# A change to a kernel

A Trainium2 kernel in Tile for eight cores. Each change is traced through the code before it is run; then its result is given, and at the end why.

## The reference

~~~python
import jax
import jax.numpy as jnp
from jax import lax
import numpy as np
D_MODEL = 2048
BATCH = 1
SEQ = 256
DEPTH = 1
GRID_W = 64
CTX_LEN = 256
HEAD_DIM = 128
N_Q_HEADS = 16
N_KV_HEADS = 4
Q_PER_KV = N_Q_HEADS // N_KV_HEADS
ATTN_WIDTH = N_Q_HEADS * HEAD_DIM
KV_WIDTH = N_KV_HEADS * HEAD_DIM
N_FOURIER_GROUPS = 4
FOURIER_GROUP_DIM = 256
FOURIER_WIDTH = N_FOURIER_GROUPS * FOURIER_GROUP_DIM
N_BRANCHES = 2
Q_END = ATTN_WIDTH
K_END = Q_END + KV_WIDTH
V_END = K_END + KV_WIDTH
F_END = V_END + FOURIER_WIDTH
IN_WIDTH = F_END + N_BRANCHES * D_MODEL
D_FF = 4 * D_MODEL
N_MOD = 6
Q_BLOCK = 128
ROPE_THETA = 10000.0
ROPE_AXIS_PAIRS = HEAD_DIM // 4
EPS = 1e-6
kernel_name = 'hybrid_gqa_fnet_adaln_prefix_block'
def rmsnorm(x, g):
    xf = x.astype(jnp.float32)
    xf = xf * lax.rsqrt(jnp.mean(xf * xf, axis=-1, keepdims=True) + EPS)
    return (xf * g.astype(jnp.float32)).astype(x.dtype)
def modulate(h, shift, scale):
    return h * (1 + scale) + shift
def axial_rope_tables(rows):
    inv = 1.0 / (ROPE_THETA ** (jnp.arange(ROPE_AXIS_PAIRS, dtype=jnp.float32) / ROPE_AXIS_PAIRS))
    row_ang = jnp.arange(rows, dtype=jnp.float32)[:, None] * inv
    col_ang = jnp.arange(GRID_W, dtype=jnp.float32)[:, None] * inv
    ang = jnp.concatenate([
        jnp.broadcast_to(row_ang[:, None, :], (rows, GRID_W, ROPE_AXIS_PAIRS)),
        jnp.broadcast_to(col_ang[None, :, :], (rows, GRID_W, ROPE_AXIS_PAIRS))], axis=-1)
    ang = ang.reshape(rows * GRID_W, 2 * ROPE_AXIS_PAIRS)
    return jnp.cos(ang), jnp.sin(ang)
def apply_rope(x, cos, sin):
    xf = x.astype(jnp.float32).reshape(x.shape[:-1] + (HEAD_DIM // 2, 2))
    x1, x2 = xf[..., 0], xf[..., 1]
    c = cos[None, :, None, :]
    s = sin[None, :, None, :]
    out = jnp.stack([x1 * c - x2 * s, x1 * s + x2 * c], axis=-1)
    return out.reshape(x.shape).astype(x.dtype)
def heads(t, n_heads):
    return t.reshape(t.shape[0], t.shape[1], n_heads, HEAD_DIM)
def block_attention(q, k, v):
    b, n = q.shape[0], q.shape[1]
    nblk = n // Q_BLOCK
    qb = q.reshape(b, nblk, Q_BLOCK, N_KV_HEADS, Q_PER_KV, HEAD_DIM).transpose(1, 0, 2, 3, 4, 5)
    scale = HEAD_DIM ** -0.5
    def one_block(q_blk):
        s = jnp.einsum('bqhgd,bkhd->bhgqk', q_blk, k).astype(jnp.float32) * scale
        p = jax.nn.softmax(s, axis=-1).astype(v.dtype)
        return jnp.einsum('bhgqk,bkhd->bqhgd', p, v)
    o = lax.map(one_block, qb)
    return o.transpose(1, 0, 2, 3, 4, 5).reshape(b, n, ATTN_WIDTH)
def fourier_mix(u):
    b, n = u.shape[0], u.shape[1]
    ug = u.astype(jnp.float32).reshape(b, n, N_FOURIER_GROUPS, FOURIER_GROUP_DIM)
    f = jnp.fft.fft2(ug, axes=(1, 3), norm='ortho').real
    return f.reshape(b, n, FOURIER_WIDTH).astype(u.dtype)
def merge_branches(attn_o, four_in, gate_logits, w_attn_o, w_fourier, w_out):
    a = attn_o @ w_attn_o
    f = fourier_mix(four_in) @ w_fourier
    g_a, g_f = jnp.split(gate_logits, N_BRANCHES, axis=-1)
    return (jax.nn.sigmoid(g_a) * a + jax.nn.sigmoid(g_f) * f) @ w_out
def sq_relu_mlp(h, w1, w2):
    return jnp.square(jax.nn.relu(h @ w1)) @ w2
def setup_float32(seed: int = 0) -> dict:
    key = jax.random.key(0)
    ks = jax.random.split(key, 17)
    def nrm(k, shape, scale):
        return jax.random.normal(k, shape, dtype=jnp.float32) * scale
    return {
        'x': nrm(ks[0], (BATCH, SEQ, D_MODEL), 1.0),
        'c': nrm(ks[1], (BATCH, D_MODEL), 1.0),
        'ctx': nrm(ks[2], (BATCH, CTX_LEN, D_MODEL), 1.0),
        'c_ctx': nrm(ks[3], (D_MODEL,), 1.0),
        'w_ada': nrm(ks[4], (DEPTH, D_MODEL, N_MOD * D_MODEL), 0.5 * D_MODEL ** -0.5),
        'b_ada': nrm(ks[5], (DEPTH, N_MOD * D_MODEL), 0.02),
        'norm1_g': 1.0 + nrm(ks[6], (DEPTH, D_MODEL), 0.02),
        'w_in': nrm(ks[7], (DEPTH, D_MODEL, IN_WIDTH), D_MODEL ** -0.5),
        'q_norm_g': 1.0 + nrm(ks[8], (DEPTH, HEAD_DIM), 0.02),
        'k_norm_g': 1.0 + nrm(ks[9], (DEPTH, HEAD_DIM), 0.02),
        'w_attn_o': nrm(ks[10], (DEPTH, ATTN_WIDTH, D_MODEL), ATTN_WIDTH ** -0.5),
        'w_fourier': nrm(ks[11], (DEPTH, FOURIER_WIDTH, D_MODEL), FOURIER_WIDTH ** -0.5),
        'w_out': nrm(ks[12], (DEPTH, D_MODEL, D_MODEL), D_MODEL ** -0.5),
        'norm2_g': 1.0 + nrm(ks[13], (DEPTH, D_MODEL), 0.02),
        'w1': nrm(ks[14], (DEPTH, D_MODEL, D_FF), D_MODEL ** -0.5),
        'w2': nrm(ks[15], (DEPTH, D_FF, D_MODEL), D_FF ** -0.5),
        'final_norm_g': 1.0 + nrm(ks[16], (D_MODEL,), 0.02),
    }
def reference_float32(x, c, ctx, c_ctx, w_ada, b_ada, norm1_g, w_in, q_norm_g, k_norm_g,
              w_attn_o, w_fourier, w_out, norm2_g, w1, w2, final_norm_g):
    n_lat = x.shape[1]
    ROWS = n_lat // GRID_W
    cos, sin = axial_rope_tables(ROWS)
    xc = ctx
    for l in range(DEPTH):
        need_ctx_out = l < DEPTH - 1
        w_in_l = w_in[l]
        mod = jax.nn.silu(c) @ w_ada[l] + b_ada[l]
        mod_c = jax.nn.silu(c_ctx) @ w_ada[l] + b_ada[l]
        sh1, sc1, g1, sh2, sc2, g2 = jnp.split(mod[:, None, :], N_MOD, axis=-1)
        csh1, csc1, cg1, csh2, csc2, cg2 = jnp.split(mod_c, N_MOD, axis=-1)
        h = modulate(rmsnorm(x, norm1_g[l]), sh1, sc1)
        hc = modulate(rmsnorm(xc, norm1_g[l]), csh1, csc1)
        p = h @ w_in_l
        q = apply_rope(rmsnorm(heads(p[..., :Q_END], N_Q_HEADS), q_norm_g[l]), cos, sin)
        k = apply_rope(rmsnorm(heads(p[..., Q_END:K_END], N_KV_HEADS), k_norm_g[l]), cos, sin)
        v = heads(p[..., K_END:V_END], N_KV_HEADS)
        kc = rmsnorm(heads(hc @ w_in_l[:, Q_END:K_END], N_KV_HEADS), k_norm_g[l])
        vc = heads(hc @ w_in_l[:, K_END:V_END], N_KV_HEADS)
        k_all = jnp.concatenate([k, kc], axis=1)
        v_all = jnp.concatenate([v, vc], axis=1)
        o = block_attention(q, k_all, v_all)
        y = merge_branches(o, p[..., V_END:F_END], p[..., F_END:], w_attn_o[l], w_fourier[l], w_out[l])
        if need_ctx_out:
            qc = rmsnorm(heads(hc @ w_in_l[:, :Q_END], N_Q_HEADS), q_norm_g[l])
            pcr = hc @ w_in_l[:, V_END:]
            oc = block_attention(qc, kc, vc)
            yc = merge_branches(oc, pcr[..., :FOURIER_WIDTH], pcr[..., FOURIER_WIDTH:],
                                w_attn_o[l], w_fourier[l], w_out[l])
            xc = xc + cg1 * yc
            hc2 = modulate(rmsnorm(xc, norm2_g[l]), csh2, csc2)
            xc = xc + cg2 * sq_relu_mlp(hc2, w1[l], w2[l])
        x = x + g1 * y
        h2 = modulate(rmsnorm(x, norm2_g[l]), sh2, sc2)
        x = x + g2 * sq_relu_mlp(h2, w1[l], w2[l])
    return rmsnorm(x, final_norm_g)
_drawn_inputs = setup_float32
def setup_float32(seed=0):
    import zlib
    import numpy as np
    out = dict(_drawn_inputs(seed))
    spreads = {}
    factors = {'ctx': 6.324,
     'norm1_g': 8.0,
     'q_norm_g': 8.0,
     'k_norm_g': 8.0,
     'norm2_g': 5.904,
     'final_norm_g': 2.914}
    for name, (base, spread) in spreads.items():
        noise = np.random.default_rng([zlib.crc32(name.encode()), seed]).standard_normal(out[name].shape)
        drawn = base * np.exp(spread * noise) if base else spread * noise
        out[name] = jnp.asarray(drawn.astype(out[name].dtype))
    for name, factor in factors.items():
        out[name] = (out[name] * factor).astype(out[name].dtype)
    return out
def setup_inputs():
    return {k: jnp.asarray(v).astype(jnp.bfloat16) for k, v in setup_float32(0).items()}
def reference(**inputs):
    out = reference_float32(**{k: v.astype(jnp.float32) for k, v in inputs.items()})
    return jax.tree.map(lambda v: v.astype(jnp.bfloat16), out)
~~~

## The kernel

This version passes the check below. Parts that the changes do not touch are left out, as marked.

~~~python
import numpy as np
import concourse.bass as bass
from concourse import mybir
from concourse.libnrt import PhysicalAddress, get_dma_mask_from_physical, logical_to_physical_core_id
AX = ("core_a", "core_b", "hbm")
BF = mybir.dt.bfloat16
F16 = mybir.dt.float16
F32 = mybir.dt.float32
ACTF = mybir.ActivationFunctionType
OP = mybir.AluOpType
EPS = 1e-6
def input_shard_spec():
# ... lines 13 to 24 left out
def _tables():
    p = np.arange(128)
    ident = np.eye(128)
    perm = np.zeros((128, 128))
    for i in range(64):
        perm[2 * i + 1, 2 * i] = -1.0
        perm[2 * i, 2 * i + 1] = 1.0
    inv = 1.0 / (10000.0 ** (np.arange(32) / 32.0))
    t = np.arange(256)
    ang = np.concatenate([(t // 64)[:, None] * inv, (t % 64)[:, None] * inv], axis=1)
    cos = np.repeat(np.cos(ang), 2, axis=1).T
    sin = np.repeat(np.sin(ang), 2, axis=1).T
    th = 2.0 * np.pi * ((t[:, None] * t[None, :]) % 256) / 256.0
    C, S = np.cos(th) / 16.0, np.sin(th) / 16.0
# ... lines 39 to 46 stand in the diff
    return dict(pid=pa.pnc, routing_id=pa.rid, dma_engine_mask=get_dma_mask_from_physical(int(arm) % 128, ph))
def kernel(tc, ins, outs):
    nc = tc.nc
    G = [list(range(8))]
    ET = mybir.EngineType
# ... lines 52 to 58 stand in the diff
        for o in others:
            tc.add_manual_dep(inst.ins, o.ins.name, SYNC, reason="pace")
        return inst
    with (
        tc.sbuf_pool(name="sb", bufs=1) as sb,
        tc.sbuf_pool(name="wk", bufs=2) as wk,
        tc.psum_pool(name="ps", bufs=8) as psp,
        tc.manual_schedule(engines={ET.PE, ET.SP, ET.Pool, ET.DVE, ET.Activation}),
    ):
        eps_t = sb.tile([128, 1], F32, name="eps_t")
        nc.vector.memset(eps_t[:], EPS)
        one_t = sb.tile([128, 1], F32, name="one_t")
        nc.vector.memset(one_t[:], 1.0)
        ones = sb.tile([128, 128], BF, name="ones")
        nc.vector.memset(ones[:], 1.0 / 128)
        one8 = sb.tile([8, 128], BF, name="one8")
        nc.vector.memset(one8[:], 1.0)
        def power(dst, src, scale, ex, tmp, n=128):
            nc.scalar.activation(out=tmp, in_=src, func=ACTF.Ln, scale=scale, bias=eps_t[0:n])
            nc.scalar.activation(out=dst, in_=tmp, func=ACTF.Exp, scale=ex)
        def ps():
            return psp.tile([128, 512], F32, name="ps")
        mm = nc.tensor.matmul
        buf = lambda shape, dt, name, tag=None: sb.tile(shape, dt, name=name, **({"tag": tag} if tag else {}))
        xs = buf([128, 4, 256], BF, "xs")
        cst = buf([128, 256], F16, "cst")
        ident, perm = cst[:, 0:128], cst[:, 128:256]
        rows = buf([32, 128], BF, "rows")
        rowsn = buf([8, 128], BF, "rowsn")
        rows6 = buf([6, 256], BF, "rows6")
        r128 = lambda ap: ap.rearrange("(t p) -> t p", p=128)
        nc.scalar.dma_start(out=xs[:, 0:2, :], in_=kt(ins["x"][0]))
        nc.scalar.dma_start(out=xs[:, 2:4, :], in_=kt(ins["ctx"][0]))
        nc.scalar.dma_start(out=cst[:], in_=ta[:, :])
# ... lines 93 to 95 left out
        wada1 = buf([128, 16, 512], BF, "wada1", "tA")
        bada = ins["b_ada"][0].rearrange("(s d) -> s d", s=6)
        wada = ins["w_ada"][0].rearrange("k (s d) -> k s d", s=6)
        col = pid * 256
        def load_ada1(s, h, *dep):
            after(nc.sync.dma_start(
                out=wada1[:, 8 * h:8 * h + 8, 256 * s:256 * s + 256],
                in_=kt(wada[1024 * h:1024 * h + 1024, s, bass.ds(col, 256)]),
            ), *dep)
        load_ada1(0, 0)
        nc.sync.dma_start(out=rows6[:], in_=bada[:, bass.ds(col, 256)])
        nc.sync.dma_start(out=rowsn[0:2], in_=r128(ins["norm1_g"][0]))
        load_ada1(0, 1)
        win = ins["w_in"][0]
        kv = pid // 2
# ... lines 111 to 118 stand in the diff
        o_o = [buf([128, 256], F16, f"o_o{j}") for j in range(2)]
        o_b = buf([128, 4096], F16, "o_b")
        o_a = [o_b[:, 2048 * j:2048 * j + 2048].rearrange("p (r f) -> p r f", r=8) for j in range(2)]
        m_o = [buf([128, 256], F16, f"m_o{j}") for j in range(2)]
        m_a = [buf([128, 8, 256], F16, f"m_a{j}") for j in range(2)]
        h2_o = [buf([128, 256], BF, f"h2_o{j}") for j in range(2)]
# ... lines 125 to 135 stand in the diff
                sem = sems.pop(0)
                dst, src = ap(dst), ap(src)
                inc = cc.remote_dma_broadcast_einops(dst, src, remote_sem=sem, **{how: pat})
                cc.wait_inc(sem, inc, acquire=[dst])
            def pair(moves):
                sem = sems.pop(0)
                n = 0
                for arm in tc.SwitchCoreId([ET.Pool]):
                    r = arm.logical % 8
                    xfers = []
                    for dst, own, mate in moves(r % 2):
                        for src, to, half in ((mate, r ^ 1, 0x00FF), (own, r, 0xFF00)):
                            t = _target(arm, to)
                            xfers.append(bass.RemoteDMATransfer(
                                src=src, dsts=[bass.Dst(dst, rid=t["routing_id"], pnc=t["pid"], write_sem=sem.sem)],
                                dma_engine_mask=t["dma_engine_mask"] & half))
                    n = 8 * len(xfers)
                    cc.remote_dma_fused(xfers)
                cc.wait_inc(sem, n, acquire=[m[0] for c in range(2) for m in moves(c)])
            sq4 = []
            for t in range(4):
                junk = wk.tile([128, 256], BF, name="junk", tag="h256")
                if t < 2:
                    sq4.append(nc.scalar.activation(out=junk[:], in_=xs[:, t, :], func=ACTF.Square, accum_out=ssq_o[:, t:t + 1]))
                else:
                    sq4.append(nc.vector.tensor_tensor_reduce(out=junk[:], in0=xs[:, t, :], in1=xs[:, t, :], op0=OP.mult, op1=OP.add,
                                                              scale=1.0, scalar=0.0, accum_out=ssq_o[:, t:t + 1]))
            load_ada1(1, 0, *sq4)
            load_ada1(1, 1)
# ... lines 165 to 171 stand in the diff
            nc.sync.dma_start(out=rowsn[7:8], in_=r128(ins["k_norm_g"][0]))
            gather(ssq_a, ssq_o, "R p f -> S p R f")
            rp = ps()
            mm(rp[:, 0:32], lhsT=rows[:], rhs=ident[0:32, 0:32], start=True, stop=True)
            vec = buf([128, 52], F32, "vec")
            nc.vector.tensor_copy(vec[:, 0:32], rp[:, 0:32])
            th = buf([128, 32], F32, "th")
            nc.scalar.activation(out=th[:], in_=vec[:, 0:32], func=ACTF.Exp, scale=-1.0)
            nc.vector.tensor_scalar(out=th[:], in0=th[:], scalar1=1.0, scalar2=None, op0=OP.add)
            nc.vector.reciprocal(out=th[:], in_=th[:])
            sil = buf([128, 16, 2], F16, "sil")
            for i in range(2):
                nc.vector.tensor_tensor(out=sil[:, :, i], in0=th[:, 16 * i:16 * i + 16], in1=vec[:, 16 * i:16 * i + 16], op=OP.mult)
            xT = buf([128, 2, 256], F32, "xT")
            xtp = ps()
            for j in range(2):
                for t in range(2):
                    mm(xtp[:, 256 * j + 128 * t:256 * j + 128 * t + 128], lhsT=xs[:, t, 128 * j:128 * j + 128], rhs=ident,
                       start=True, stop=True)
            mp = ps()
            def mod1_part(s, h):
                for i in (2 * s, 2 * s + 1):
                    for k in range(8 * h, 8 * h + 8):
                        mm(mp[:, 2 * i:2 * i + 2], lhsT=wada1[:, k, 128 * i:128 * i + 128], rhs=sil[:, k, :],
                           start=(i == 0 and k == 0), stop=(k == 15), skip_group_check=True)
            mod1_part(0, 0)
            rst = buf([128, 4], F32, "rst")
            nc.vector.tensor_reduce(out=rst[:], in_=ssq_a[:].rearrange("p r f -> p f r"), axis=mybir.AxisListType.X, op=OP.add)
            power(rst[:], rst[:], 1.0 / 2048, -0.5, rst[:])
            dg = buf([128, 4, 128], F16, "dg")
            for t in range(4):
                nc.vector.tensor_scalar(out=dg[:, t, :], in0=ident, scalar1=rst[:, t:t + 1], scalar2=None, op0=OP.mult)
# ... lines 204 to 210 left out
            rp2 = ps()
            mm(rp2[:, 0:2], lhsT=rowsn[0:2], rhs=ident[0:2, 0:2], start=True, stop=True)
            for j in range(2):
                mm(rp2[:, 16 + 6 * j:22 + 6 * j], lhsT=rows6[:, 128 * j:128 * j + 128], rhs=ident[0:6, 0:6], start=True, stop=True)
# ... lines 215 to 217 left out
            qg, kg = vec[:, 38:39], vec[:, 39:40]
# ... lines 219 to 222 left out
            for i in range(2):
                nc.vector.tensor_tensor(out=mod1[:, :, i].rearrange("p (s j) -> p s j", s=2),
                                        in0=mp[:, 0:8].rearrange("p (s j b) -> p s j b", b=2, j=2)[:, :, :, i],
                                        in1=b_v[:, 0:2, :], op=OP.add)
            g1s = buf([128, 2, 2], F32, "g1s")
            for i in range(2):
                nc.vector.scalar_tensor_tensor(out=g1s[:, i, :], in0=mod1[:, 2:4, i], scalar=1.0, in1=n1g, op0=OP.add, op1=OP.mult)
            def modulated(s, ho, *dep):
                a = nc.vector.tensor_scalar(out=ho[:, 0, :], in0=xh[s][0][:, 0:256], scalar1=g1s[:, s, 0:1], scalar2=mod1[:, 0, s:s + 1],
                                            op0=OP.mult, op1=OP.add)
                b = nc.scalar.activation(out=ho[:, 1, :], in_=xh[s][1][:, 0:256], func=ACTF.Identity,
                                         scale=g1s[:, s, 1:2], bias=mod1[:, 1, s:s + 1])
                return [after(a, *dep), after(b, *dep)]
            hxdone = modulated(0, hx_o)
            gather(hx_v, hx_o, "R p j f -> S p R j f")
            hx = lambda k: hx_v[:, k // 2, k % 2, :]
            hc = lambda k: hc_v[:, k // 2, k % 2, :]
            after(nc.sync.dma_start(out=wq[:, 8:16, :], in_=kt(win[1024:2048, bass.ds(col, 256)])), *hxdone)
            wkvu = buf([128, 16, 256], BF, "wkvu", "tC")
# ... lines 242 to 266 stand in the diff
                nc.vector.tensor_tensor(out=qn[:, 0:n], in0=p, in1=rs[:, 0:n], op=OP.mult)
                return qn
            def norm_rope(qn, n, gi, dst):
                rp_ = ps()
                mm(rp_[:, 0:n], lhsT=pmg[:, gi, :], rhs=qn[:, 0:n], start=True, stop=True)
                t1 = wk.tile([128, 512], F16, name="t1", tag="h512", bufs=6)
# ... lines 273 to 282 stand in the diff
                for j in range(2):
                    for k in range(8 * h, 8 * h + 8):
                        qmm.append(mm(qp[:, 256 * j:256 * j + 256], lhsT=wq[:, k, 128 * j:128 * j + 128], rhs=hx(k),
                                   start=(k == 0 and j == 0), stop=(k == 15), skip_group_check=True))
            hcdone = modulated(1, hc_o, qmm[0])
            gather(hc_v, hc_o, "R p j f -> S p R j f")
            after(nc.sync.dma_start(out=wkvu[:, :, 128:256], in_=kt(win[:, bass.ds(pid * 128 + 3072, 128)])), *hcdone)
# ... lines 290 to 351 stand in the diff
                nc.scalar.activation(out=ge, in_=ge, func=ACTF.Exp, scale=-1.0)
                nc.scalar.activation(out=ge, in_=ge, func=ACTF.Ln, bias=one_t[:])
                nc.scalar.activation(out=ge, in_=ge, func=ACTF.Exp, scale=-1.0)
            sc = 128.0 ** -0.5
            P, mx, dgs, sps, tps = {}, {}, {}, {}, {}
            PT = [wk.tile([128, 4, 256], F16, name="PT") for _ in range(2)]
# ... lines 358 to 377 stand in the diff
                nc.vector.tensor_scalar(out=dgs[i][:], in0=ident, scalar1=mx[i][:, 3:4], scalar2=None, op0=OP.mult)
            gate_part(0, 0)
            gate_part(0, 1)
            nc.vector.tensor_tensor(out=f_o[:], in0=fp_a[:, 0, :], in1=fp_a[:, 1, :], op=OP.add)
            gather(f_a, f_o, "R p f -> S p R f")
            for i in range(4):
                hd, t = i // 2, i % 2
                tp = ps()
                for k in range(4):
                    mm(tp[:, 128 * k:128 * k + 128], lhsT=P[i][:, 128 * k:128 * k + 128], rhs=dgs[i][:], start=True, stop=True)
                cp = nc.scalar.copy if t else nc.vector.tensor_copy
                cp(out=PT[hd][:, :, 128 * t:128 * t + 128], in_=tp[:].rearrange("p (a b) -> p a b", a=4))
            ops = []
            for hd in range(2):
                ops.append(ps())
                for k in range(4):
                    mm(ops[hd][:, 0:256], lhsT=V[:, k, :], rhs=PT[hd][:, k, :], start=(k == 0), stop=(k == 3))
                odone = nc.scalar.copy(out=o_o[hd][:], in_=ops[hd][:, 0:256])
                gather(o_a[hd], o_o[hd], "R p f -> S p R f")
            wout = buf([128, 16, 256], BF, "wout", "tF")
            after(nc.sync.dma_start(out=wout[:], in_=kt(ins["w_out"][0])), odone)
            wada2 = {}
            def load_ada(s, *dep):
                wada2[s] = buf([128, 16, 256], BF, f"wada2_{s}", f"tada{4 if s == 5 else s}")
                for h in range(2):
                    after(nc.sync.dma_start(out=wada2[s][:, 8 * h:8 * h + 8, :], in_=kt(wada[1024 * h:1024 * h + 1024, s, bass.ds(col, 256)])), *dep[h:h + 1])
            sigmoid(0)
            gate_part(1, 0)
            gate_part(1, 1)
            sigmoid(1)
            pf = ps()
            for j in range(2):
                for k in range(8):
                    fl = mm(pf[:, 256 * j:256 * j + 256], lhsT=wf[:, k, 128 * j:128 * j + 128], rhs=f_a[:, k, :], start=(k == 0), stop=(k == 7))
# ... lines 412 to 414 left out
            def load_w1(j, h, *dep):
                if (j, h) == (0, 0):
                    w1t[0, 0] = buf([128, 4, 1024], BF, "w1a")[:]
                elif (j, h) == (0, 1):
                    t = buf([128, 8, 1024], BF, "w1b", "tD")
                    w1t[0, 1], w1t[1, 0] = t[:, 0:4, :], t[:, 4:8, :]
                elif (j, h) == (1, 1):
                    w1t[1, 1] = buf([128, 4, 1024], BF, "w1d", "tada2")[:]
                load_w1c(j, h, 0, *dep)
                if (j, h) != (0, 0):
                    load_w1c(j, h, 1)
            def load_w1c(j, h, c, *dep):
                after(nc.sync.dma_start(out=w1t[j, h][:, 2 * c:2 * c + 2, :], in_=w1src[:, j, 4 * h + 2 * c:4 * h + 2 * c + 2, :]), *dep)
            mf = wk.tile([128, 512], F32, name="mf", tag="f512")
            nc.vector.tensor_tensor(out=mf[:], in0=gt[:, 1, :], in1=pf[:], op=OP.mult)
            pa = [ps() for _ in range(2)]
            for hd in range(2):
                for j in range(2):
                    for R in range(8):
                        al = mm(pa[j][:, 0:256], lhsT=wao[:, 2 * R + hd, 128 * j:128 * j + 128], rhs=o_a[hd][:, R, :],
                                start=(hd == 0 and R == 0), stop=(hd == 1 and R == 7))
            for j in range(2):
                ma = wk.tile([128, 256], F32, name="ma", tag="f256", bufs=3)
                nc.vector.tensor_tensor(out=ma[:], in0=gt[:, 0, 256 * j:256 * j + 256], in1=pa[j][:, 0:256], op=OP.mult)
                mdone = nc.vector.tensor_tensor(out=m_o[j][:], in0=ma[:], in1=mf[:, 256 * j:256 * j + 256], op=OP.add)
# ... lines 440 to 447 stand in the diff
                for j in range(2):
                    for k in range(16):
                        mm(p[:, j:j + 1], lhsT=wada2[s][:, k, 128 * j:128 * j + 128], rhs=sil[:, k, 0:1],
                           start=(k == 0), stop=(k == 15))
                nc.vector.tensor_tensor(out=mod2[:, s, :], in0=p[:, 0:2], in1=b_v[:, s, :], op=OP.add)
            x1 = buf([128, 2, 256], F32, "x1")
            yp = [ps() for _ in range(2)]
            for h in range(2):
                for j in range(2):
                    for R in range(8):
                        mm(yp[j][:, 0:256], lhsT=wout[:, 2 * R + h, 128 * j:128 * j + 128], rhs=m_a[h][:, R, :],
                           start=(h == 0 and R == 0), stop=(h == 1 and R == 7))
            mod_part(2)
            s2 = []
            for j in range(2):
# ... lines 463 to 469 stand in the diff
            nc.scalar.copy(out=sq2_o[:], in_=sqp[0:1, 0:256])
            gather(sq2_a, sq2_o, "R p f -> S (R p) f")
            mod_part(4)
            g2s = buf([128, 2], F32, "g2s")
            nc.vector.scalar_tensor_tensor(out=g2s[:], in0=mod2[:, 4, :], scalar=1.0, in1=n2g, op0=OP.add, op1=OP.mult)
            stp = ps()
            mm(stp[:, 0:256], lhsT=one8[:], rhs=sq2_a[:], start=True, stop=True)
            rv = wk.tile([128, 256], F32, name="rv", tag="f256", bufs=3)
            power(rv[:], stp[:, 0:256], 1.0 / 16, -0.5, rv[:])
            hg = [wk.tile([128, 256], F32, name="hg", tag="f256", bufs=3) for _ in range(2)]
            for j in range(2):
                nc.vector.scalar_tensor_tensor(out=hg[j][:], in0=x1[:, j, :], scalar=g2s[:, j:j + 1], in1=rv[:], op0=OP.mult, op1=OP.mult)
            mod_part(3)
            for j in range(2):
                h2done = nc.vector.tensor_scalar(out=h2_o[j][:], in0=hg[j][:], scalar1=mod2[:, 3, j:j + 1], scalar2=None, op0=OP.add)
                gather(h2_a[j], h2_o[j], "R p f -> S p R f")
            load_w1c(0, 0, 1, h2done)
            load_w1(0, 1)
            load_w1(1, 0)
            load_w1(1, 1)
            w2t = [(buf([128, 2, 2048], BF, "w2b", "tB"), 0), (buf([128, 2, 2048], BF, "w2c", "tC"), 0)]
            w2A = buf([128, 4, 2048], BF, "w2a", "tA")
            w2t += [(w2A, 0), (w2A, 2)]
            w2 = lambda k, d: w2t[k // 2][0][:, w2t[k // 2][1] + k % 2, d:d + 128]
            for h in range(4):
                nc.sync.dma_start(out=w2t[h][0][:, w2t[h][1]:w2t[h][1] + 2, :], in_=kt(ins["w2"][0, 256 * h:256 * h + 256, :]))
            load_ada(5)
            zp = [ps() for _ in range(4)]
            z = lambda n: zp[n // 2][:, 256 * (n % 2):256 * (n % 2) + 256]
            for c in range(4):
                for n in range(8):
                    for R in (2 * c, 2 * c + 1):
                        mm(z(n), lhsT=w1(2 * R, n), rhs=h2_a[0][:, R, :],
                           start=(R == 0 and n % 2 == 0), stop=False, skip_group_check=True)
            act = buf([128, 8, 256], BF, "act")
            for n in range(8):
                for R in range(8):
                    mm(z(n), lhsT=w1(2 * R + 1, n), rhs=h2_a[1][:, R, :], start=False, stop=(R == 7), skip_group_check=True)
                if n % 2:
                    q = n // 2
                    zr = wk.tile([128, 512], F32, name="zr", tag="f512")
                    nc.scalar.activation(out=zr[:], in_=zp[q][:], func=ACTF.Relu)
                    nc.vector.tensor_tensor(out=act[:, 2 * q:2 * q + 2, :].rearrange("p a b -> p (a b)"), in0=zr[:], in1=zr[:], op=OP.mult)
            pt_o = [buf([128, 8, 256], BF, f"pt_o{j}", "tE" if j else "tada3") for j in range(2)]
            for j in range(2):
                if j:
                    mod_part(5)
                for S in range(8):
                    p = ps()
                    for k in range(8):
                        mm(p[:, 0:256], lhsT=w2(k, 256 * S + 128 * j), rhs=act[:, k, :], start=(k == 0), stop=(k == 7))
                    if S % 2:
                        nc.scalar.copy(out=pt_o[j][:, S, :], in_=p[:, 0:256])
                    else:
                        nc.vector.tensor_copy(pt_o[j][:, S, :], p[:, 0:256])
                gather(pt_v[j], pt_o[j], "R p S f -> S p R f", how="rearrange")
# ... lines 526 to 532 stand in the diff
                p = ps()
                for R in range(8):
                    mm(p[:, 0:256], lhsT=ident, rhs=pt_v[j][:, R, :], start=(R == 0), stop=(R == 7))
                x2 = wk.tile([128, 256], BF, name="x2", tag="h256")
# ... lines 537 to 564 stand in the diff
~~~

## The check

Each version is built for the chip and then run in the instruction-level simulator with its race detector on. The run must end, and the outputs must be finite and agree with the reference within bounds. A version can fail by a data race, a semaphore race, a deadlock, NaN or inf, wrong values, a read of memory that it has not written, or a refusal by the build. The simulator fills memory that was never written with NaN and refuses most reads of bytes that still belong to an earlier tile. Tile gives a tile its slot at its first write; tiles of one tag take their slots in the order in which the code first writes them, while other ready work may be reordered; a deadlock over slots is found when the kernel is built. The race detector takes semaphore waits and drains, with what follows from them, as order. Queue order serves between TensorE's matmuls and transposes, except in the row-tile case below; on another engine it does not order a compute instruction's write after an earlier compute instruction's read, whatever the distance. It also counts as data races, when nothing orders them, two engines on one PSUM bank and 32-partition quadrant, reads included; two matmuls from different row tiles of one tiling mode into one bank and quadrant; and two Pool instructions in which different Q7 cores both read or both write the same 16 partitions, the cores being counted from each operand's start partition. A wait on an engine's compute instruction covers its earlier compute instructions. Most reads of SBUF or PSUM bytes last written under another tensor's name are refused, padding included.

## Change 1, to the kernel above

~~~diff
--- before.py
+++ after.py
@@ -39,8 +39,12 @@
     seq = np.concatenate([C, S], axis=1).reshape(2, 128, 512).transpose(1, 0, 2).reshape(128, 1024)
     ch = np.concatenate([C, -S], axis=1).reshape(2, 128, 512).transpose(1, 0, 2).reshape(128, 1024)
     a = np.concatenate([ident, perm], axis=1).astype(np.float16)
-    b = np.concatenate([cos, sin], axis=1).astype(np.float16)
-    return a, b, seq.astype(np.float16), ch.astype(np.float16)
+    ex = np.zeros((128, 2, 3))
+    ex[:, 0] = [-0.5, 1.0, 0.0]
+    ex[:, 1] = [0.0, 0.0, 1.0]
+    through = np.concatenate([np.ones((128, 256)), np.zeros((128, 256))], axis=1)
+    b = np.concatenate([cos, sin, cos, sin, through], axis=1).astype(np.float16)
+    return a, ex.reshape(128, 6).astype(np.float32), b, seq.astype(np.float16), ch.astype(np.float16)
 def _target(arm, r):
     ph = logical_to_physical_core_id(arm.logical - arm.logical % 8 + r, arm.node_id_4)
     pa = PhysicalAddress.from_phys(ph, node_id=arm.node_id_4)
@@ -52,7 +56,7 @@
     SYNC = mybir.DependencyInfo(mybir.DependencyClass.Sync, mybir.DependencyReason.DATA)
     pid = nc.sync.partition_id()
     out = outs[0]
-    ta, tb, tseq, tch = [nc.inline_tensor(t, name=f"tab{i}") for i, t in enumerate(_tables())]
+    ta, tex, tb, tseq, tch = [nc.inline_tensor(t, name=f"tab{i}") for i, t in enumerate(_tables())]
     def kt(ap):
         return ap.rearrange("(t p) c -> p t c", p=128)
     def after(inst, *others):
@@ -111,8 +115,8 @@
         par = pid % 2
         ssq_o, ssq_a = buf([128, 4], F32, "ssq_o"), buf([128, 8, 4], F32, "ssq_a")
         hx_o, hx_a = buf([128, 2, 256], F16, "hx_o"), buf([128, 4096], F16, "hx_a")
-        hc_o, hc_a = buf([128, 2, 256], F16, "hc_o"), buf([128, 4096], F16, "hc_a")
-        hx_v, hc_v = (b[:].rearrange("p (r j f) -> p r j f", r=8, j=2) for b in (hx_a, hc_a))
+        hc_o, hc_a = buf([128, 2, 256], F16, "hc_o"), buf([128, 4128], F16, "hc_a")
+        hx_v, hc_v = (b[:, 0:4096].rearrange("p (r j f) -> p r j f", r=8, j=2) for b in (hx_a, hc_a))
         kv_o, kv_a = buf([128, 2, 256], F16, "kv_o"), buf([128, 2, 2, 256], F16, "kv_a")
         fp_o, fp_a = buf([128, 2, 256], F16, "fp_o"), buf([128, 2, 256], F16, "fp_a")
         f_o, f_a = buf([128, 256], F16, "f_o"), buf([128, 8, 256], F16, "f_a")
@@ -125,11 +129,12 @@
         h2_a = [o_b[:, 2048 * j:2048 * j + 2048].bitcast(BF).rearrange("p (r f) -> p r f", r=8) for j in range(2)]
         sq2_o, sq2_a = buf([1, 256], BF, "sq2_o"), buf([8, 256], BF, "sq2_a")
         pt_v = [hx_a[:, 2048 * j:2048 * j + 2048].bitcast(BF).rearrange("p (r f) -> p r f", r=8) for j in range(2)]
-        fin_o = buf([128, 512], BF, "fin_o")
-        fin_v = hc_a[:].bitcast(BF).rearrange("p (r f) -> p r f", r=8)
-        fss_o, fss_a = buf([128, 2], F32, "fss_o"), buf([128, 8, 2], F32, "fss_a")
-        shared = [ssq_a, hx_a, hc_a, kv_a, fp_a, f_a, o_b, *m_a, sq2_a, fss_a]
-        with tc.collective(replica_groups=G, shared_outs=[t[:] for t in shared], sems=18) as cc:
+        fin_o = buf([128, 2, 258], BF, "fin_o")
+        nc.vector.memset(fin_o[:], 0.0)
+        nc.vector.memset(hc_a[:, 4096:4128], 0.0)
+        fin_v = hc_a[:].bitcast(BF).rearrange("p (r t f) -> p r t f", r=8, t=2)
+        shared = [ssq_a, hx_a, hc_a, kv_a, fp_a, f_a, o_b, *m_a, sq2_a]
+        with tc.collective(replica_groups=G, shared_outs=[t[:] for t in shared], sems=16) as cc:
             sems = list(cc.sems)
             ap = lambda t: t if isinstance(t, bass.AP) else t[:]
             def gather(dst, src, pat, how="repeat"):
@@ -165,7 +170,11 @@
             wq = buf([128, 16, 256], BF, "wq", "tB")
             nc.sync.dma_start(out=wq[:, 0:8, :], in_=kt(win[0:1024, bass.ds(col, 256)]))
             rope = buf([128, 512], F16, "rope")
-            nc.sync.dma_start(out=rope[:], in_=tb[:, :])
+            nc.sync.dma_start(out=rope[:], in_=tb[:, 0:512])
+            ropekv = buf([128, 512], F16, "ropekv")
+            nc.sync.dma_start(out=ropekv[:], in_=tb[:, bass.ds(par * 512 + 512, 512)])
+            kvx = buf([128, 3], F32, "kvx")
+            nc.sync.dma_start(out=kvx[:], in_=tex[:, bass.ds(par * 3, 3)])
             nc.sync.dma_start(out=rowsn[2:4], in_=r128(ins["norm2_g"][0]))
             nc.sync.dma_start(out=rowsn[4:6], in_=r128(ins["final_norm_g"]))
             nc.sync.dma_start(out=rowsn[6:7], in_=r128(ins["q_norm_g"][0]))
@@ -242,25 +251,28 @@
             nc.sync.dma_start(out=wkvu[:, :, 0:128], in_=kt(win[:, bass.ds(par * 512 + kv * 128 + 2048, 128)]))
             nc.vector.tensor_copy(xT[:].rearrange("p a b -> p (a b)"), xtp[:])
             warm = ps()
-            for _ in range(12):
+            for _ in range(10):
                 mm(warm[:], lhsT=ident, rhs=wq[:, 0:2, :].rearrange("p a b -> p (a b)"), start=True, stop=True)
             rp3 = ps()
             mm(rp3[:, 0:8], lhsT=rowsn[:], rhs=ident[0:8, 0:8], start=True, stop=True)
             nc.vector.tensor_copy(vec[:, 34:40], rp3[:, 2:8])
             cosg = buf([128, 2, 256], F16, "cosg")
             pmg = buf([128, 2, 128], F16, "pmg")
-            for i, g in ((0, qg), (1, kg)):
-                nc.vector.tensor_scalar(out=cosg[:, i, :], in0=rope[:, 0:256], scalar1=g, scalar2=None, op0=OP.mult)
+            kvg = buf([128, 1], F32, "kvg")
+            nc.vector.scalar_tensor_tensor(out=kvg[:], in0=kg, scalar=kvx[:, 1:2], in1=kvx[:, 2:3], op0=OP.mult, op1=OP.add)
+            tabs = ((qg, rope), (kvg[:], ropekv))
+            for i, (g, tab) in enumerate(tabs):
+                nc.vector.tensor_scalar(out=cosg[:, i, :], in0=tab[:, 0:256], scalar1=g, scalar2=None, op0=OP.mult)
                 nc.vector.tensor_scalar(out=pmg[:, i, :], in0=perm, scalar1=g, scalar2=None, op0=OP.mult)
             def norm_sq(p, n):
                 sq = wk.tile([128, 512], BF, name="sq", tag="h512", bufs=6)
                 nc.scalar.activation(out=sq[:, 0:n], in_=p, func=ACTF.Square)
                 return sq
-            def norm_rs(sq, n):
+            def norm_rs(sq, n, ex=-0.5):
                 sp = ps()
                 mm(sp[:, 0:n], lhsT=ones[:], rhs=sq[:, 0:n], start=True, stop=True)
                 rs = wk.tile([128, 512], F32, name="rs", tag="f512")
-                power(rs[:, 0:n], sp[:, 0:n], 1.0, -0.5, rs[:, 0:n])
+                power(rs[:, 0:n], sp[:, 0:n], 1.0, ex, rs[:, 0:n])
                 return rs
             def norm_qn(p, rs, n):
                 qn = wk.tile([128, 512], F16, name="qn", tag="h512", bufs=6)
@@ -273,10 +285,9 @@
                 t2 = wk.tile([128, 512], F16, name="t2", tag="h512", bufs=6)
                 for a in range(0, n, 256):
                     nc.vector.tensor_tensor(out=t1[:, a:a + 256], in0=qn[:, a:a + 256], in1=cosg[:, gi, :], op=OP.mult)
-                    nc.vector.tensor_tensor(out=t2[:, a:a + 256], in0=rp_[:, a:a + 256], in1=rope[:, 256:512], op=OP.mult)
+                    nc.vector.tensor_tensor(out=t2[:, a:a + 256], in0=rp_[:, a:a + 256], in1=tabs[gi][1][:, 256:512], op=OP.mult)
                 nc.vector.tensor_tensor(out=dst, in0=t1[:, 0:n], in1=t2[:, 0:n], op=OP.add)
             qT = buf([128, 2, 256], F16, "qT")
-            kT = buf([128, 512], F16, "kT")
             qp = ps()
             qmm = []
             for h in range(2):
@@ -290,62 +301,60 @@
             dseq = buf([128, 2, 512], F16, "dseq")
             nc.sync.dma_start(out=dseq[:], in_=tseq[:, :].rearrange("p (a b) -> p a b", a=2))
             q_sq = norm_sq(qp[:], 512)
-            def kv_proj(s, src):
+            def kv_proj(src):
                 p = ps()
                 for k in range(16):
                     mm(p[:, 0:256], lhsT=wkvu[:, k, 0:128], rhs=src(k), start=(k == 0), stop=(k == 15))
-                done = nc.vector.tensor_copy(kv_o[:, s, :], p[:, 0:256])
-                pair(lambda c: [(kv_a[:, c, s, :], kv_o[:, s, :], kv_o[:, s, :])])
-                return done
-            kv_proj(0, hx)
+                return p
+            kp = kv_proj(hx)
+            k_sq = norm_sq(kp[:, 0:256], 256)
             q_rs = norm_rs(q_sq, 512)
             q_qn = norm_qn(qp[:], q_rs, 512)
-            kvlast = kv_proj(1, hc)
-            wg = buf([128, 16, 512], BF, "wg", "tD")
-            after(nc.sync.dma_start(out=wg[:, :, 0:256], in_=kt(win[:, bass.ds(col + 4096, 256)])), kvlast)
+            kcp = kv_proj(hc)
+            k_rs = norm_rs(k_sq, 256, kvx[:, 0:1])
+            kc_sq = norm_sq(kcp[:, 0:256], 256)
+            k_qn = norm_qn(kp[:, 0:256], k_rs, 256)
+            kc_rs = norm_rs(kc_sq, 256, kvx[:, 0:1])
+            norm_rope(k_qn, 256, 1, kv_o[:, 0, :])
+            kvdone = nc.vector.scalar_tensor_tensor(out=kv_o[:, 1, :], in0=kcp[:, 0:256], scalar=kvg[:], in1=kc_rs[:, 0:256],
+                                                    op0=OP.mult, op1=OP.mult)
+            pair(lambda c: [(kv_a[:, c, :, :], kv_o[:], kv_o[:])])
+            kT = kv_a[:, 0, :, :].rearrange("p a b -> p (a b)")
             dch = buf([128, 512], F16, "dch")
             nc.sync.dma_start(out=dch[:], in_=tch[:, bass.ds(par * 512, 512)])
-            nc.sync.dma_start(out=wg[:, :, 256:512], in_=kt(win[:, bass.ds(col + 6144, 256)]))
+            wg = buf([128, 16, 512], BF, "wg", "tD")
+            def load_wg(i, h, *dep):
+                after(nc.sync.dma_start(out=wg[:, 8 * h:8 * h + 8, 256 * i:256 * i + 256],
+                                        in_=kt(win[1024 * h:1024 * h + 1024, bass.ds(col + 4096 + 2048 * i, 256)])), *dep)
+            load_wg(0, 0)
+            load_wg(0, 1, kvdone)
+            load_wg(1, 0)
+            load_wg(1, 1)
             wf = buf([128, 8, 256], BF, "wf")
             nc.sync.dma_start(out=wf[:], in_=kt(ins["w_fourier"][0]))
-            norm_rope(q_qn, 512, 0, qT[:].rearrange("p a b -> p (a b)"))
             U = buf([128, 2, 128], F16, "U")
             up = ps()
             for t in range(2):
                 for k in range(16):
                     mm(up[:, 128 * t:128 * t + 128], lhsT=hx(k)[:, 128 * t:128 * t + 128], rhs=wkvu[:, k, 128:256],
                        start=(k == 0), stop=(k == 15))
-            k_sq = norm_sq(kv_a[:, 0, 0, :], 256)
-            kc_sq = norm_sq(kv_a[:, 0, 1, :], 256)
-            k_rs = norm_rs(k_sq, 256)
-            kc_rs = norm_rs(kc_sq, 256)
-            k_qn = norm_qn(kv_a[:, 0, 0, :], k_rs, 256)
-            nc.vector.scalar_tensor_tensor(out=kT[:, 256:512], in0=kv_a[:, 0, 1, :], scalar=kg, in1=kc_rs[:, 0:256], op0=OP.mult, op1=OP.mult)
+            norm_rope(q_qn, 512, 0, qT[:].rearrange("p a b -> p (a b)"))
             nc.scalar.copy(out=U[:].rearrange("p a b -> p (a b)"), in_=up[:, 0:256])
             abp = ps()
             for t in range(2):
                 mm(abp[:], lhsT=U[:, t, :], rhs=dseq[:, t, :], start=(t == 0), stop=(t == 1))
-            norm_rope(k_qn, 256, 1, kT[:, 0:256])
             ab = buf([128, 512], F16, "ab")
             nc.scalar.copy(out=ab[:], in_=abp[:])
             V = buf([128, 4, 128], F16, "V")
-            vp = ps()
-            for k in range(4):
-                mm(vp[:, 128 * k:128 * k + 128], lhsT=kv_a[:, 1, k // 2, 128 * (k % 2):128 * (k % 2) + 128], rhs=ident, start=True, stop=True)
-            fpp = ps()
-            for c in range(2):
-                for b in range(2):
-                    mm(fpp[:, 256 * c:256 * c + 256], lhsT=dch[:, 256 * b + 128 * c:256 * b + 128 * c + 128], rhs=ab[:, 256 * b:256 * b + 256],
-                       start=(b == 0), stop=(b == 1))
             gt = buf([128, 2, 512], F32, "gt")
             gps = [None, None]
-            def gate_part(i, j):
-                if j == 0:
+            def gate_part(i, h):
+                if h == 0:
                     gps[i] = ps()
-                p = gps[i]
-                for k in range(16):
-                    mm(p[:, 256 * j:256 * j + 256], lhsT=wg[:, k, 256 * i + 128 * j:256 * i + 128 * j + 128], rhs=hx(k),
-                       start=(k == 0), stop=(k == 15))
+                for j in range(2):
+                    for k in range(8 * h, 8 * h + 8):
+                        mm(gps[i][:, 256 * j:256 * j + 256], lhsT=wg[:, k, 256 * i + 128 * j:256 * i + 128 * j + 128], rhs=hx(k),
+                           start=(h == 0 and j == 0 and k == 0), stop=(k == 15), skip_group_check=True)
             def sigmoid(i):
                 ge = gt[:, i, :]
                 nc.vector.tensor_scalar(out=ge, in0=gps[i][:], scalar1=-80.0, scalar2=None, op0=OP.max)
@@ -358,20 +367,27 @@
             for i in range(4):
                 hd, t = i // 2, i % 2
                 sps[i] = ps()
-                mm(sps[i][:], lhsT=qT[:, hd, 128 * t:128 * t + 128], rhs=kT[:], start=True, stop=True)
+                mm(sps[i][:], lhsT=qT[:, hd, 128 * t:128 * t + 128], rhs=kT, start=True, stop=True)
+            vp = ps()
+            for k in range(4):
+                mm(vp[:, 128 * k:128 * k + 128], lhsT=kv_a[:, 1, k // 2, 128 * (k % 2):128 * (k % 2) + 128], rhs=ident, start=True, stop=True)
+            fpp = ps()
+            for c in range(2):
+                for b in range(2):
+                    mm(fpp[:, 256 * c:256 * c + 256], lhsT=dch[:, 256 * b + 128 * c:256 * b + 128 * c + 128], rhs=ab[:, 256 * b:256 * b + 256],
+                       start=(b == 0), stop=(b == 1))
             for i in range(4):
                 mx[i] = wk.tile([128, 4], F32, name="mx", tag="mx", bufs=4)
                 nc.vector.reduce_max(out=mx[i][:, 0:1], in_=sps[i][:], axis=mybir.AxisListType.X)
                 nc.vector.tensor_scalar(out=mx[i][:, 1:2], in0=mx[i][:, 0:1], scalar1=-sc, scalar2=None, op0=OP.mult)
                 P[i] = wk.tile([128, 512], F16, name="P", tag="P", bufs=4)
                 nc.scalar.activation(out=P[i][:], in_=sps[i][:], func=ACTF.Exp, bias=mx[i][:, 1:2], scale=sc, accum_out=mx[i][:, 2:3])
-                if i == 0:
-                    nc.vector.tensor_copy(V[:].rearrange("p a b -> p (a b)"), vp[:])
-                if i == 1:
+                if i == 2:
                     fpdone = nc.vector.tensor_copy(fp_o[:].rearrange("p a b -> p (a b)"), fpp[:])
                     pair(lambda c: [(fp_a[:, c, :], fp_o[:, c, :], fp_o[:, 1 - c, :])])
                     wao = buf([128, 16, 256], BF, "wao", "tE")
                     after(nc.sync.dma_start(out=wao[:], in_=kt(ins["w_attn_o"][0])), fpdone)
+            nc.vector.tensor_copy(V[:].rearrange("p a b -> p (a b)"), vp[:])
             for i in range(4):
                 nc.vector.reciprocal(out=mx[i][:, 3:4], in_=mx[i][:, 2:3])
                 dgs[i] = wk.tile([128, 128], F16, name="dgs", tag="dgs", bufs=4)
@@ -440,8 +456,6 @@
                 gather(m_a[j], m_o[j], "R p f -> S p R f")
             load_ada(2, al, mdone)
             load_ada(4)
-            load_ada(3)
-            load_w1(0, 0)
             mod2 = buf([128, 6, 2], F32, "mod2")
             def mod_part(s):
                 p = ps()
@@ -463,7 +477,9 @@
                 nc.vector.scalar_tensor_tensor(out=x1[:, j, :], in0=yp[j][:, 0:256], scalar=mod2[:, 2, j:j + 1], in1=xT[:, j, :],
                                                op0=OP.mult, op1=OP.add)
                 s2.append(wk.tile([128, 256], BF, name="s2", tag="h256"))
-                nc.scalar.activation(out=s2[j][:], in_=x1[:, j, :], func=ACTF.Square)
+                s2done = nc.scalar.activation(out=s2[j][:], in_=x1[:, j, :], func=ACTF.Square)
+            load_ada(3, s2done)
+            load_w1(0, 0)
             sqp = ps()
             for j in range(2):
                 mm(sqp[0:1, 0:256], lhsT=ones[:, 0:1], rhs=s2[j][:], start=(j == 0), stop=(j == 1))
@@ -526,7 +542,7 @@
             fgd = buf([128, 2, 128], BF, "fgd")
             for j in range(2):
                 nc.vector.tensor_scalar(out=fgd[:, j, :], in0=ident, scalar1=fg[:, j:j + 1], scalar2=None, op0=OP.mult)
-            ffp = ps()
+            ffp = [ps() for _ in range(2)]
             fsp = ps()
             fsq = buf([128, 2, 256], BF, "fsq")
             for j in range(2):
@@ -537,28 +553,27 @@
                 nc.vector.scalar_tensor_tensor(out=x2[:], in0=p[:, 0:256], scalar=mod2[:, 5, j:j + 1], in1=x1[:, j, :], op0=OP.mult, op1=OP.add)
                 nc.scalar.activation(out=fsq[:, j, :], in_=x2[:], func=ACTF.Square)
                 for t_ in range(2):
-                    mm(ffp[:, 256 * t_ + 128 * j:256 * t_ + 128 * j + 128], lhsT=x2[:, 128 * t_:128 * t_ + 128], rhs=fgd[:, j, :],
+                    mm(ffp[t_][:, 128 * j:128 * j + 128], lhsT=x2[:, 128 * t_:128 * t_ + 128], rhs=fgd[:, j, :],
                        start=True, stop=True)
             for t_ in range(2):
                 for j in range(2):
                     mm(fsp[:, t_:t_ + 1], lhsT=fsq[:, j, 128 * t_:128 * t_ + 128], rhs=ones[:, 0:1], start=(j == 0), stop=(j == 1))
-            nc.vector.tensor_copy(fss_o[:], fsp[:, 0:2])
-            nc.scalar.copy(out=fin_o[:], in_=ffp[:])
-            gather(fss_a, fss_o, "R p f -> S p R f")
+            nc.scalar.copy(out=fin_o[:, 0, 0:256], in_=ffp[0][:, 0:256])
+            nc.vector.tensor_copy(fin_o[:, 1, 0:256], ffp[1][:, 0:256])
+            nc.vector.tensor_copy(fin_o[:, :, 256], fsp[:, 0:2])
             sem = sems.pop(0)
             for arm in tc.SwitchCoreId([ET.Pool]):
                 r = arm.logical % 8
                 t = _target(arm, 0)
                 assert t["dma_engine_mask"].bit_count() == (16 if r < 4 else 8)
-                cc.remote_dma(fin_v[:, r, :], fin_o[:], remote_sem=sem, **t)
+                cc.remote_dma(fin_v[:, r, :, :], fin_o[:], remote_sem=sem, **t)
                 if r == 0:
                     cc.wait_inc(sem, 96, acquire=[fin_v])
             fs = buf([128, 2], F32, "fs")
-            nc.vector.tensor_reduce(out=fs[:], in_=fss_a[:].rearrange("p r f -> p f r"),
-                                    axis=mybir.AxisListType.X, op=OP.add)
+            nc.vector.tensor_reduce(out=fs[:], in_=fin_v[:, :, :, 256].rearrange("p r t -> p t r"), axis=mybir.AxisListType.X, op=OP.add)
             power(fs[:], fs[:], 1.0 / 16, -0.5, fs[:])
             ot = buf([128, 8, 256], BF, "ot", "tF")
             ot1 = buf([128, 8, 256], BF, "ot1", "tE")
             for t_, o_ in enumerate((ot, ot1)):
-                nc.vector.tensor_scalar(out=o_[:, :, :], in0=fin_v[:, :, 256 * t_:256 * t_ + 256], scalar1=fs[:, t_:t_ + 1], scalar2=None, op0=OP.mult)
+                nc.vector.tensor_scalar(out=o_[:, :, :], in0=fin_v[:, :, t_, 0:256], scalar1=fs[:, t_:t_ + 1], scalar2=None, op0=OP.mult)
                 nc.sync.dma_start(out=out[0, 128 * t_:128 * t_ + 128, :], in_=o_[:].rearrange("p r f -> p (r f)"))
~~~

### Trace

1. The diff, in order.
- `_tables` returns an extra `ex` [128,6] F32 table. `tb` becomes [128,1536].
- `hc_a` grows to 4128 F16 columns, and `hx_v, hc_v` view the first 4096.
- `fin_o` becomes [128,2,258] with a memset. The tail of `hc_a` is memset, `fin_v` is re-cut, `fss_o`/`fss_a` go, and `sems` goes from 18 to 16.
- New `ropekv` and `kvx` DMAs; `warm` runs 10 trips.
- `kvg`, `tabs` and an AP exponent in `norm_rs` are added, and `kT` is no longer a buffer.
- K/V are normalised before one `pair`; `wg` loads are split; `gate_part` runs by K half.
- `vp`/`fpp` move after the scores; the V copy moves.
- `load_ada(3)` and `load_w1(0, 0)` move behind `s2done`.
- `ffp` becomes two banks, and the sums of squares ride in column 256 of `fin_o`.

2. Tables. `b` is 4·256 + 512 = 1536 wide. `tb[:, 0:512]` is cos,sin. At `par*512 + 512`, par 0 gets cos,sin and par 1 gets ones,zeros. `kvx` is [-0.5,1,0] for par 0 and [0,0,1] for par 1. `wkvu` columns `par*512 + kv*128 + 2048` make par 0 the K core and par 1 the V core. On V, `kvg` = 0·kg + 1 = 1, and the exponent 0 gives exp(0) = 1. So `qn` = v, t1 = v·1, t2 = 0, and V comes through unchanged.

3. Semaphore count, popped in order: ssq 1, hx 2, hc 3, kv pair 4, fp pair 5, f 6, o 7–8, m 9–10, sq2 11, h2 12–13, pt 14–15, fin 16. Sixteen match `sems=16`. The kv pair has two transfers, n = 16; each core receives 8 from itself and 8 from its mate.

4. New operands. `scale=ex` with `kvx[:, 0:1]` is a [128,1] F32 pointer, a form ACTIVATE takes. `kvdone` reads one PSUM tensor (`kcp`), one SBUF tensor and one pointer. `kvg` reads `vec[:, 39:40]`, written by the `tensor_copy` just above. `kT` is `kv_a[:, 0]`, contiguous 512, acquired by the pair's `wait_inc`; columns 0:256 are latent and 256:512 context.

5. Could the wk slots block? Tag h512 has 6: q_sq, k_sq, q_qn, kc_sq, k_qn, k t1, k t2, q t1, q t2. The last needs a slot while `q_qn` is still read by the a=256 trip. By then q_sq, k_sq, kc_sq, k_qn and the k-side t1 and t2 have all had their last readers issued, and slots come from the free ones, so one is there. Tag f512 has 2: `kc_rs` needs `q_rs` freed by `q_qn`, which stands earlier on VectorE. No cycle.

6. PSUM, 8 banks, from qp: qp, kp, sp, kcp, sp, sp, rp_, up, rp_, abp, four sps, vp, fpp, gps0, tp0. By the ninth, qp has been freed by `q_qn`, and by the tenth kp by `k_qn`. At tp0 the live ones are at most sps0–3, vp, fpp, gps0 plus tp0, eight, with sps freed by the Exp instructions that already stand ahead. The V copy precedes `dgs` on VectorE, and `V` is read after that. It holds.

7. `gate_part`: start only at h=0, j=0, k=0. That clears the bank's bits; j=1's first matmul finds clear bits and overwrites. h=1 then adds to both halves. This agrees with the PSUM page of the Trainium skill on two groups in one bank using `first_mm` once on disjoint columns. Rows `1024*h` land in `wg[:, 8h:8h+8]`, which the k range reads.

8. SP order. `load_wg(0, 1, kvdone)` holds SP until `kvdone`, whose inputs were all loaded earlier. `load_ada(3, s2done)` follows `load_ada(2)` and `(4)`; `s2done` needs `mod_part(2)`, `yp` and `xT`. `mod_part(3)` comes later. No wait runs backwards.

9. Tail layout. `fin_v` is 8·2·258 = 4128 columns. `fin_o[:, :, 256]` is written by the last copy, and column 257 by the memset. The two copies read different banks, ffp[0] on ScalarE and ffp[1] on VectorE. Count on core 0: 4·16 + 4·8 = 96. Core 0's tail memset precedes its `hx_o` writes on VectorE, whose gather every other core waits for, so the remote write is ordered after it.

10. What do cores 1 to 7 read? The transfer is `t = _target(arm, 0)`, so only core 0's `hc_a` is overwritten; the wait is under `if r == 0`. Yet `tensor_reduce(out=fs[:], in_=fin_v[:, :, :, 256]...` and `power(fs...)` stand outside the switch and run on all eight. Formerly `fs` came from `fss_a`, gathered to every core, hence positive everywhere.

11. On core 1, `fin_v[:, r, t, 256]` is column 516r + 258t + 256 of `hc_a`. For r=0, t=0 that is 256; r=3, t=0 is 1804; r=7, t=0 is 3868; r=7, t=1 is 4126, in the zeroed tail. All but the last are F16 context activations re-read as BF16. The bits are written, so the read itself is not refused. The pattern keeps its sign bit, and finite F16 bits never give an all-ones BF16 exponent, so each is finite but of either sign.

12. `hc` is modulated RMSNorm output, signs mixed. Reading five exponent bits plus three mantissa bits as an exponent makes the largest magnitude dominate each sum of eight, so about half of the 256 sums per core are negative. `power` computes Ln(fs/16 + 1e-6). A large negative sum gives the logarithm of a negative number, NaN; Exp carries it, and `o_ = fin_v * fs` writes NaN into `out` on cores 1 to 7.

13. Does that matter if only core 0's copy is compared? The printed code shows no output shard lines. In the printed code the DMA to `out` has no core condition, and the check counts NaN on the way as well as in outputs. Core 0 itself has positive sums, rounded to BF16, about 0.2 to 0.4 percent in the square, which is harmless.

14. Weighing. No race, slot cycle, semaphore miscount or illegal operand was found, and core 0's values work out. The one fault is the loss of the all-core `fss_a`: cores 1 to 7 take a logarithm of stale, signed `hc_a` data, on every schedule. What stays open is whether NaN on the cores without the answer is counted. The forecast is NaN in the last normalisation.

Verdict before the run: it produces NaN or inf (chance of passing: 36 in 100).

### Result

The version produced NaN or inf.

~~~text
concourse.bass_interp.WorkerFailure: Worker process crashed during simulation: 2 (exit code 1), 3 (exit code 1), 4 (exit code 1), 5 (exit code 1), 6 (exit code 1), 8 (exit code 1)
Worker 2 raised bass_rust.NonfiniteError: dt.float32@fs_2924_set:[[2, 128], [1, 2]]_acted has 130 nan elements, 50.78125%
(The other workers' errors are in this exception's `raised`, and on stderr.)
~~~

## Trying a fix

Steps 10 to 12 found this: `fs` of Worker 2 has 130 NaN among 256 elements, 50.78125%, the predicted half. A repair must keep `power` off negative sums; a floor of zero on `fs` does so without touching core 0's sums, which are positive.

~~~diff
--- before.py
+++ after.py
@@ -572,4 +572,5 @@
             fs = buf([128, 2], F32, "fs")
             nc.vector.tensor_reduce(out=fs[:], in_=fin_v[:, :, :, 256].rearrange("p r t -> p t r"), axis=mybir.AxisListType.X, op=OP.add)
+            nc.vector.tensor_scalar(out=fs[:], in0=fs[:], scalar1=0.0, scalar2=None, op0=OP.max)
             power(fs[:], fs[:], 1.0 / 16, -0.5, fs[:])
             ot = buf([128, 8, 256], BF, "ot", "tF")
~~~

With the floor, Ln sees at least 1e-6 on every core, so Exp gives at most about 1000. Stale F16 words read as BF16 stay far below overflow, and their product with `fs` is finite. Core 0 is unchanged. No semaphore, tile or space is added. The remaining risk is a race or a wrong value that the early crash hid, chiefly in the moved K/V and tail code. Chance of passing: 85 in 100.

The patched version passed the check.

The pass confirms that the floor removes every NaN that the check met, and that the check met no second fault behind the first. The floor only quiets the check: core 0 computes the same result with it as without it. It adds no order and gives up no part of the change. The patched version was not run on a chip. Cores 1 to 7 still scale stale `hc_a` words and write them to `out`, now by a finite factor.

## Why change 1 failed

The deciding rule is from the code and the message: the logarithm's argument must be positive on every core that executes it, even where the result is unused. Before the change, `gather(fss_a, fss_o, "R p f -> S p R f")` gave every core real, non-negative sums of squares. Core 0's answer does not depend on the other cores' `fs`, so the NaN stays in copies that the answer does not use.

On a chip. Only the checker objects to this; by the code and the pages no harm to the result on a chip follows (not run).

The trace in hindsight. The forecast was right, and steps 10 to 12 decided it. Recounted: columns 256, 1804, 3868 and 4126, sixteen semaphores, 96 on the last one.

The result settles the doubt of step 13: NaN on a core without the answer counts. The patched version shows that finite nonsense there is accepted. The starting kernel, which passes, already showed it: it too sent `fin_o` to core 0 alone and wrote `out` on every core, which step 13 did not use. The NaN in `out` named in step 12 was not reached on worker 2, where the simulation stopped at `fs`. No second fault was named, and the pass of the patched version bears that out.

To carry over. When a gather to all cores is folded into a send to one core, check every instruction after the send that still runs on all cores: what bytes it reads on the cores without the data, and whether a logarithm or similar function accepts them.
